# A change to a kernel

A Trainium2 kernel in raw Bass. Each change is traced through the code before it is run; then its result is given, and at the end why.

## The inputs

From the reference program:

~~~python
D_MODEL = 1024
BATCH = 1
SEQ = 256
DEPTH = 2
DEC_BATCH = 1
DEC_SEQ = 256
PAST_LEN = 128
N_EVEN = (DEPTH + 1) // 2
N_ODD = DEPTH // 2
ALPHA = (2.0 * DEPTH) ** 0.25
BETA = (8.0 * DEPTH) ** -0.25
LN_EPS = 1e-5
D_FF = 2816
CONV_W = 4
CONV_PAD_LEFT = 2
ML_WIDTH = D_MODEL
ML_HEADS = 4
ML_DH = ML_WIDTH // ML_HEADS
ML_QKV_BLOCK = 4
ML_NBLK = ML_WIDTH // ML_QKV_BLOCK
ML_CHUNK = 128
LRU_WIDTH = D_MODEL
LRU_BLOCKS = 16
LRU_BDIM = LRU_WIDTH // LRU_BLOCKS
LRU_C = 8.0
HG_HEADS = 8
HG_DH = 128
HG_WIDTH = HG_HEADS * HG_DH
HG_CHUNK = 16
RET_HEADS = 4
RET_DK = 256
RET_DV = 256
RET_QK_WIDTH = RET_HEADS * RET_DK
RET_WIDTH = RET_HEADS * RET_DV
RET_CHUNK = 128
ROPE_BASE = 10000.0
EVEN_SIZES = [ML_WIDTH, ML_WIDTH, LRU_WIDTH, LRU_WIDTH]
ODD_SIZES = [HG_WIDTH] * 5 + [RET_QK_WIDTH, RET_QK_WIDTH, RET_WIDTH, RET_WIDTH]
EVEN_IN = sum(EVEN_SIZES)
ODD_IN = sum(ODD_SIZES)
kernel_name = 'hybrid_bidir_mlstm_rglru_hgrn2_retnet_encoder'
~~~

The reference program's inputs, by name, type and shape:

~~~text
x_prompt: float32 [1, 256, 1024]
x_sample: float32 [1, 256, 1024]
ffn_a_w_in: float32 [2, 1024, 5632]
ffn_a_w_out: float32 [2, 2816, 1024]
ffn_b_w_in: float32 [2, 1024, 5632]
ffn_b_w_out: float32 [2, 2816, 1024]
ln_g: float32 [2, 3, 1024]
ln_b: float32 [2, 3, 1024]
ev_w_in: float32 [1, 1024, 4096]
ev_w_out: float32 [1, 2048, 1024]
ml_conv_w: float32 [1, 4, 1024]
ml_conv_b: float32 [1, 1024]
ml_wq: float32 [1, 256, 4, 4]
ml_wk: float32 [1, 256, 4, 4]
ml_wv: float32 [1, 256, 4, 4]
ml_w_ig: float32 [1, 2, 3072, 4]
ml_b_ig: float32 [1, 2, 4]
ml_w_fg: float32 [1, 2, 3072, 4]
ml_b_fg: float32 [1, 2, 4]
ml_norm_g: float32 [1, 1024]
lru_conv_w: float32 [1, 4, 1024]
lru_conv_b: float32 [1, 1024]
lru_w_a: float32 [1, 2, 16, 64, 64]
lru_b_a: float32 [1, 2, 1024]
lru_w_x: float32 [1, 2, 16, 64, 64]
lru_b_x: float32 [1, 2, 1024]
lru_lambda: float32 [1, 2, 1024]
od_w_in: float32 [1, 1024, 9216]
od_w_out: float32 [1, 2048, 1024]
hg_lb_logits: float32 [2, 1024]
hg_norm_g: float32 [1, 1024]
ret_norm_g: float32 [1, 1024]
~~~

## The kernel

This version passes the check below. Parts that the changes do not touch are left out, as marked.

~~~python
from contextlib import ExitStack
import concourse.bass as bass
import numpy as np
from concourse import mybir
F32 = mybir.dt.float32
F32R = mybir.dt.float32r
U8 = mybir.dt.uint8
ALU = mybir.AluOpType
ACT = mybir.ActivationFunctionType
P = 128
SEQS, L = 2, 256
T = SEQS * L
SB = L // P
NB = SEQS * SB
D = 1024
KD = D // P
FF = 2816
FT = FF // P
KH = FT // 2
# ... lines 20 to 22 left out
IN_SLOTS, OUT_SLOTS = 2 * FT, 2 * KD
EV_SLOTS, OD_SLOTS = 5 * KD, 10 * KD
NH = 4
HT = 2
HG = 8
LEVELS = 7
BY_ACT = (0, 1, 3, 4, 6, 7)
LOW_DVE = (4, 7)
PAD = 3
VEC = {}
for _name, _n in (("ln_g", 6 * KD), ("ln_b", 6 * KD), ("ml_cw", 4 * KD), ("ml_cb", KD), ("ml_g", KD),
                  ("lru_cw", 4 * KD), ("lru_cb", KD), ("b_a", 2 * KD), ("b_x", 2 * KD), ("lam", 2 * KD),
                  ("lb", 2 * KD), ("hg_g", KD), ("ret_g", KD)):
    VEC[_name] = sum(n for _, n in VEC.values()), _n
NV = sum(n for _, n in VEC.values())
CON = {}
for _name, _n in (("ident", P), ("mean_d", P), ("mean_256", P), ("mean_128", P), ("ones", P),
                  ("tri", 2 * L), ("bd", 32)):
    CON[_name] = sum(n for _, n in CON.values()), _n
NC = sum(n for _, n in CON.values())
NO = 2 * L + NH * 3 * P
def build(nc, a):
    off = [(nc.sbuf_base + 63) // 64 * 64]
    def at(name, shape, dt, where):
        return nc.alloc_sbuf_tensor_at(name, shape, dt, offset=where)
# ... lines 48 to 52 left out
    def sb(name, shape, dt=F32, area=off):
        t = at("sb_" + name, shape, dt, area[0])
        area[0] += size(shape, dt)
        assert area[0] <= nc.sbuf_usable_end, (name, area[0], nc.sbuf_usable_end)
        return t
    w4 = sb("w4", [P, 3, KD, 4])
    wg = sb("wg", [P, 3 * KD, 4, NH])
    off[0] = (off[0] + 511) // 512 * 512
    x = sb("x", [P, KD, T])
    xh = sb("xh", [P, KD, T], F32R)
    xl = sb("xl", [P, KD, T], F32R)
# ... lines 64 to 69 stand in the diff
    gb = sb("gb", [NH, 4])
    sel = sb("sel", [NH, NH, P])
    sp = sb("sp", [P, 3, 2 * KD])
# ... lines 73 to 78 stand in the diff
    negM = sb("negM", [NH, 2, T], F32, ev_area)
    thr = sb("thr", [NH, 2, T], F32, ev_area)
    free = (max(odd_area[0], ev_area[0]) + 511) // 512 * 512
    fa = [free]
    hh = sb("hh", [P, FT, T], F32R, fa)
    hl = sb("hl", [P, FT, T], F32R, fa)
    sg = sb("sg", [P, 2, T], F32, fa)
    hf = sb("hf", [P, 2, T], F32, fa)
    lt = at("sb_lt", [P, 4, T], F32, fa[0] - 4 * T * 4)
    mask_f = at("sb_mask_f", [P, LEVELS, P], F32, fa[0] - LEVELS * P * 4)
    ma = [free]
    yhA = sb("yhA", [P, KD, T], F32R, ma)
    ylA = sb("ylA", [P, KD, T], F32R, ma)
    yB = ma[0]
    yhB = sb("yhB", [P, KD, T], F32R, ma)
    ylB = sb("ylB", [P, KD, T], F32R, ma)
    q_all = at("sb_q_all", [P, KD, T], F32, free)
    k_all = at("sb_k_all", [P, KD, T], F32, free + KD * T * 4)
# ... lines 97 to 103 left out
    bd = sb("bd", [P, 3, P], F32, e0)
    assert e0[0] <= ev_area[0]
    e1 = [va[0]]
    gf = at("sb_gf", [NH, 2, T], F32, ev_area[0] - 2 * T * 4)
# ... lines 108 to 127 left out
    gst = at("sb_gst", [P, KD, T], F32, yB + KD * T * 4)
    vst = at("sb_vst", [P, KD, NB, P], F32, yB)
# ... lines 130 to 134 left out
    KQ = sb("KQ", [P, 2, 2, T], F32, ha)
# ... lines 136 to 143 left out
    rv, hrs, hsq = hi_, ks, ho
# ... lines 145 to 154 left out
    def cn(name):
        o, n = CON[name]
        return con[:, o:o + n]
    def vc(name, i, n=1):
        return vec[:, bass.ds(VEC[name][0] + i, n)]
    ident, tri = cn("ident"), cn("tri")
# ... lines 161 to 170 left out
    with ExitStack() as ctx:
        ps = ctx.enter_context(nc.psum_tensor("ps", [P, 8, T], F32))
        def sem(name):
            return ctx.enter_context(nc.semaphore("s_" + name))
        const_in, odd_in, out_done = sem("const_in"), sem("odd_in"), sem("out_done")
        x_in = [sem(f"x_in{k}") for k in range(KD)]
        raw_in, bd_in = [sem("raw_in0"), sem("raw_in1")], sem("bd_in")
        hi_done, lo_done, w_used = sem("hi_done"), sem("lo_done"), sem("w_used")
# ... lines 179 to 184 stand in the diff
        scaled = sem("scaled")
        silu_done, glu_done, h_done = sem("silu_done"), sem("glu_done"), sem("h_done")
        um_zero, u_ev, c_lin, c_done, bd_done = sem("um_zero"), sem("u_ev"), sem("c_lin"), sem("c_done"), sem("bd_done")
        q_mm, k_mm, v_mm, q_ev, k_ev, v_ev = (sem(n) for n in ("q_mm", "k_mm", "v_mm", "q_ev", "k_ev", "v_ev"))
        vt_mm, vt_ev, gates_mm, gtok_ev, rows_mm = (sem(n) for n in ("vt_mm", "vt_ev", "gates_mm", "gtok_ev", "rows_mm"))
        rows_a, g_done, marg_done, thr_done, gT_mm, gT_ev = (
            sem(n) for n in ("rows_a", "g_done", "marg_done", "thr_done", "gT_mm", "gT_ev"))
        mb_mm, part_in, qk_mm, t_done, e_done, s_done = (
            sem(n) for n in ("mb_mm", "part_in", "qk_mm", "t_done", "e_done", "s_done"))
        den_mm, abs_done, dmax_done, att_done, z_done = (
            sem(n) for n in ("den_mm", "abs_done", "dmax_done", "att_done", "z_done"))
        pv_mm, hv_done, hmean_mm, hcen_done, hsq_done = (
            sem(n) for n in ("pv_mm", "hv_done", "hmean_mm", "hcen_done", "hsq_done"))
        hvar_mm, hvar_in, hrstd_done = sem("hvar_mm"), sem("hvar_in"), sem("hrstd_done")
        mix_done = sem("mix_done")
        lzero, lu_ev, lx_done, lg_mm, gelu_done, lt_done = (
            sem(n) for n in ("lzero", "lu_ev", "lx_done", "lg_mm", "gelu_done", "lt_done"))
        la_done, lw_done, lsq_done, lix_done = (
            sem(n) for n in ("la_done", "lw_done", "lsq_done", "lix_done"))
        a_sig, a_i, a_q, a_kq, a_g, a_vt_mm, a_vt = (
            sem(n) for n in ("a_sig", "a_i", "a_q", "a_kq", "a_g", "a_vt_mm", "a_vt"))
        a_diag_mm, a_diag, a_cp, a_lv_mm, a_up, a_pred = (
            sem(n) for n in ("a_diag_mm", "a_diag", "a_cp", "a_lv_mm", "a_up", "a_pred"))
        a_off_mm, a_off, a_pv, a_sq, a_var, a_vin, a_rstd = (
            sem(n) for n in ("a_off_mm", "a_off", "a_pv", "a_sq", "a_var", "a_vin", "a_rstd"))
        r_q, r_k, rv_ev, rg_ev, rvt_mm, rvt_ev, rqk_mm, ratt_done, rz_ev, rz_done = (
            sem(n) for n in ("r_q", "r_k", "rv_ev", "rg_ev", "rvt_mm", "rvt_ev", "rqk_mm", "ratt_done", "rz_ev",
                             "rz_done"))
        kinds = ["ffn", "even", "ffn", "ffn", "odd", "ffn"]
        own = {"ffn": IN_SLOTS, "even": EV_SLOTS, "odd": OD_SLOTS}
        outs = {"ffn": OUT_SLOTS, "even": KD, "odd": KD}
        stages = []
        for kind in kinds:
            n0 = sum(own[k] + outs[k] for k, _, _ in stages)
            stages.append((kind, n0, sum(k == "ffn" for k, _, _ in stages)))
        MIX_EVEN, MIX_ODD = NH + KD, HG + NH
        EV_U, EV_M, EV_G = (lambda t: 3 * t), (lambda t: 3 * t + 1), (lambda t: 3 * t + 2)
        EV_Z = {(0, 0): 24, (0, 1): 25, (1, 0): 30, (1, 1): 31, (2, 0): 34, (2, 1): 35, (3, 0): 36, (3, 1): 37}
        ROW_BANKS = (3, 4, 5, 7)
# ... lines 224 to 232 left out
        class Slot:
            def __init__(self, n0, i, per, j):
                self.half, self.par = n0 // 2 + (per // 2) * i + j // 2, j % 2
                self.n = 2 * self.half + self.par
        block = ctx.enter_context(nc.Block())
        @block.sync
        def _(sync):
            def load(src, kt, sl):
                sync.wait_ge(hi_done, sl.n + 1)
                sync.wait_ge(lo_done, sl.n + 1)
                sync.dma_start(raw[:, sl.par, 0:kt * P], src).then_inc(raw_in[sl.par], 16)
            def stream(w, first, n, kt, n0, begun=False):
                if begun:
                    load(slot_of(w, first + 1), kt, Slot(n0, 0, 2, 1))
                with sync.Fori(int(begun), n // 2) as i:
                    for j in range(2):
                        load(slot_of(w, first + 2 * i + j), kt, Slot(n0, i, 2, j))
            def slot_of(w, n):
                return w[bass.ds(n, 1), :, :].rearrange("a p c -> (a p) c")
            load(slot_of(a["w_in"], 0), KD, Slot(0, 0, 2, 0))
            for k in range(KD):
                sync.dma_start(x[:, k, :], a["x_in"][k, :, :]).then_inc(x_in[k], 16)
            for kind, n0, fi in stages:
                if kind == "ffn":
                    stream(a["w_in"], fi * IN_SLOTS, IN_SLOTS, KD, n0, begun=n0 == 0)
                    stream(a["w_out"], fi * OUT_SLOTS, OUT_SLOTS, KH, n0 + IN_SLOTS)
                elif kind == "even":
                    for t in range(KD):
                        for j in (EV_U(t), EV_M(t), EV_G(t)):
                            load(slot_of(a["w_ev"], j), KD, Slot(n0, 0, 2, j))
# ... lines 263 to 271 left out
                    stream(a["w_evo"], 0, KD, KD, n0 + EV_SLOTS)
                else:
                    sync.wait_ge(mix_done, MIX_EVEN)
                    sync.dma_start(odc[:], a["odc"]).then_inc(odd_in, 16)
                    stream(a["w_od"], 0, OD_SLOTS, KD, n0)
                    stream(a["w_odo"], 0, KD, KD, n0 + OD_SLOTS)
# ... lines 278 to 280 left out
                    sync.wait_ge(x_act, len(BY_ACT) * (len(stages) - 1) + by_act)
                else:
                    sync.wait_ge(x_dve, (KD - len(BY_ACT)) * (len(stages) - 1) + k + 1 - by_act)
                sync.dma_start(a["out"][k, :, :], x[:, k, :]).then_inc(out_done, 16)
            sync.wait_ge(out_done, 16 * KD)
        @block.gpsimd
        def _(pool):
            pool.sem_inc(lo_done, 2)
            for t, name in ((con, "con"), (vec, "vec"), (mask_f, "pmask"), (w4, "w4"), (wg, "wg"), (gb, "gb"), (sel, "sel")):
                pool.dma_start(t[:], a[name]).then_inc(const_in, 16)
            def lo(kt, sl):
                pool.wait_ge(hi_done, sl.n + 3)
                n = kt * P
                pool.tensor_tensor(wl[:, sl.par, 0:n], raw[:, sl.par, 0:n], wh[:, sl.par, 0:n].bitcast(F32),
                                   ALU.subtract).then_inc(lo_done, 1)
            def los(n, kt, n0, last, begun=False):
                if begun:
                    lo(kt, Slot(n0, 0, 2, 2))
                with pool.Fori(int(begun), n // 2 - 1) as i:
                    for j in range(1, 3):
                        lo(kt, Slot(n0, i, 2, j))
                lo(kt, Slot(n0, n // 2 - 1, 2, 1))
                if last:
                    lo(last, Slot(n0, n // 2 - 1, 2, 2))
            def low_of_x(n):
                for k in range(KD):
                    if k not in LOW_DVE:
                        pool.wait_ge(xh_done, KD * n + k + 1)
                        pool.tensor_tensor(xl[:, k, :], x[:, k, :], xh[:, k, :].bitcast(F32),
                                           ALU.subtract).then_inc(xl_pool, 1)
            lo(KD, Slot(0, 0, 2, 0))
            low_of_x(0)
            lo(KD, Slot(0, 0, 2, 1))
            for st, (kind, n0, fi) in enumerate(stages):
                more = st < len(stages) - 1
                if kind == "ffn":
                    los(IN_SLOTS, KD, n0, KH, begun=True)
                    los(OUT_SLOTS, KH, n0 + IN_SLOTS, KD if more else 0)
                elif kind == "even":
                    los(EV_SLOTS, KD, n0, KD, begun=True)
                    los(KD, KD, n0 + EV_SLOTS, KD if more else 0)
                else:
                    los(OD_SLOTS, KD, n0, KD, begun=True)
                    los(KD, KD, n0 + OD_SLOTS, KD if more else 0)
                if more:
                    lo(KD, Slot(stages[st + 1][1], 0, 2, 1))
                    low_of_x(st + 1)
        @block.tensor
        def _(pe):
            pe.sem_inc(w_used, 2)
            def proj(bank, kt, sl, rh, rl, start=True, stop=True, ks=None):
                first, end = ks or (0, kt)
# ... lines 333 to 336 left out
                for k in range(first, end):
# ... lines 338 to 340 left out
                    mm = pe.matmul(out, w_h, rl(k), start=False, stop=stop and k == kt - 1)
                if end == kt:
                    mm.then_inc(w_used, 1)
            def of_x(bank, sl, fresh=None, ks=None):
                def x_h(k):
                    if fresh is not None:
                        pe.wait_ge(xh_done, KD * fresh + k + 1)
                    return xh[:, k, :]
# ... lines 349 to 354 left out
            def ffn_in(fi, n0, st):
                with pe.Fori(0, FT // 2) as i:
                    for b in range(2):
                        pe.wait_ge(glu_done, FT * fi + 2 * i + b + 1)
                        of_x(2 * b, Slot(n0, i, 4, 2 * b), st if b == 0 else None)
                        of_x(2 * b + 1, Slot(n0, i, 4, 2 * b + 1))
            def out_phase(ln, n0, kt, parts, second_half=None):
                per = len(parts)
                def tiles(i, first=False):
                    for b in range(2):
                        pe.wait_ge(y_done, KD * ln + 2 * i + b + 1)
                        for kh, (rh, rl) in enumerate(parts):
                            if first and b == 0 and kh == 1:
                                pe.wait_ge(*second_half)
                            if first and per == 1:
                                proj(4 + b, kt, Slot(n0, i, 2, b), rh(b == 0), rl, ks=(0, KD - HT))
                            else:
                                proj(4 + b, kt, Slot(n0, i, 2 * per, per * b + kh), rh(False), rl,
                                     start=kh == 0, stop=kh == per - 1)
                    if first and per == 1:
                        rh, rl = parts[0]
# ... lines 376 to 385 stand in the diff
                pe.matmul(ps[:, 6, :], cn("mean_d"), lt[:, 0, :], start=True, stop=False)
                pe.wait_ge(sq_done, (KD - 1) * ln + KD - 2)
                pe.matmul(ps[:, 7, :], cn("mean_d"), lt[:, 1, :], start=True, stop=False)
                pe.wait_ge(y_done, KD * (ln + 1) + 2)
                pe.matmul(ps[:, 6, :], cn("mean_d"), x[:, KD - 1, :], start=False, stop=True).then_inc(mean_mm, 1)
                pe.wait_ge(sq_done, (KD - 1) * (ln + 1))
                pe.matmul(ps[:, 7, :], cn("mean_d"), lt[:, 2, :], start=False, stop=True).then_inc(var_mm, 1)
            def head_mean(c, bank, src, banked):
                pe.wait_ge(hv_done, c + 1)
                banked()
                for z in range(HT):
                    mm = pe.matmul(ps[:, bank, :], cn("mean_256"), src[:, z, :], start=z == 0, stop=z == HT - 1)
                mm.then_inc(hmean_mm, 1)
            def head_var(c, bank, src):
                pe.wait_ge(hsq_done, c + 1)
                for z in range(HT):
                    mm = pe.matmul(ps[:, bank, :], cn("mean_256"), src(z), start=z == 0, stop=z == HT - 1)
                mm.then_inc(hvar_mm, 1)
            def even(n0, st):
                def sl(j):
                    return Slot(n0, 0, 2, j)
                def gates_and_vt(m):
# ... lines 408 to 410 left out
                    for part, src in enumerate((q_all[:, m, :], k_all[:, m, :], vf[:])):
                        for b in range(NB):
                            first, last = m == 0 and part == 0 and b == 0, m == KD - 1 and part == 2
                            mm = pe.matmul(ps[:, 6, b * 4 * NH:(b + 1) * 4 * NH], src[:, b * P:(b + 1) * P],
                                           wg[:, part * KD + m, :, :].rearrange("p y h -> p (y h)"),
                                           start=first, stop=last, skip_group_check=True)
                    if m == KD - 1:
                        mm.then_inc(gates_mm, 1)
                    pe.wait_ge(lt_done, 4 * m + 4)
                    for b in range(NB):
                        mm = pe.transpose(ps[:, 7, b * P:(b + 1) * P], vf[:, b * P:(b + 1) * P], ident)
                    mm.then_inc(vt_mm, 1)
                for t in range(KD):
# ... lines 424 to 447 left out
                    pe.matmul(ps[:, bq, :], bd[:, 0, :], cc[:], start=True, stop=True).then_inc(q_mm, 1)
                    pe.wait_ge(u_ev, t + 1)
                    pe.matmul(ps[:, bk, :], bd[:, 1, :], cc[:], start=True, stop=True).then_inc(k_mm, 1)
                    pe.wait_ge(lt_done, 4 * t + 1)
                    pe.matmul(ps[:, bv, :], bd[:, 2, :], um[:, :, 2:2 + L], start=True, stop=True).then_inc(v_mm, 1)
                gates_and_vt(KD - 1)
                pe.wait_ge(gtok_ev, 1)
                for y in range(4):
                    if y == 3:
                        pe.wait_ge(vt_ev, KD)
                    for b in range(NB):
                        mm = pe.transpose(ps[0:NH, ROW_BANKS[y], b * P:(b + 1) * P], gtok[:, b, y, :], ident)
                    mm.then_inc(rows_mm, 1)
# ... lines 461 to 463 left out
                for d in range(2):
                    for b in range(NB):
                        o = (d * NB + b) * NH
                        mm = pe.transpose(ps[:, 4, o:o + NH], gi[:, d, b * P:(b + 1) * P], ident[0:NH, 0:NH])
                mm.then_inc(gT_mm, 1)
                def keys_queries(h):
                    for q in range(SEQS):
                        for sb_ in range(SB):
                            for z in range(HT):
                                o = q * L + sb_ * P
                                mm = pe.matmul(ps[:, 6 + q, sb_ * L:(sb_ + 1) * L], k_all[:, HT * h + z, o:o + P],
                                               q_all[:, HT * h + z, q * L:(q + 1) * L],
                                               start=z == 0, stop=z == HT - 1)
                    mm.then_inc(qk_mm, 1)
# ... lines 478 to 485 left out
                for h in range(NH):
# ... lines 487 to 491 left out
                    for d in range(2):
                        pe.matmul(ps[:, 2 + d, :], sel[:, h, :], negM[:, d, :], start=True, stop=True).then_inc(mb_mm, 1)
# ... lines 494 to 512 left out
                    for d, E in enumerate((Ef, Eb)):
                        pe.wait_ge(s_done, 2 * h + d + 1)
                        for q in range(SEQS):
                            pe.matmul(ps[:, 2 + d, q * L:(q + 1) * L], cn("ones"), E[:, q, 0:L], start=True, stop=False)
                            o = q * L + (P if d == 0 else 0)
                            mm = pe.matmul(ps[:, 2 + d, o:o + P], cn("ones"), E[:, q, L:L + P], start=False, stop=True)
                        mm.then_inc(den_mm, 1)
# ... lines 520 to 541 left out
                    for z in range(HT):
                        for q in range(SEQS):
                            for sb_ in range(SB):
                                o = (HT * h + z) * P
                                mm = pe.matmul(ps[:, 2 + z, q * L:(q + 1) * L], vT[:, q * SB + sb_, o:o + P],
                                               att[:, q, sb_, :], start=sb_ == 0, stop=sb_ == SB - 1)
                    mm.then_inc(pv_mm, 1)
# ... lines 549 to 557 left out
            def odd(n0, st):
                def sl(j):
                    return Slot(n0, 0, 2, j)
                for m in range(5):
                    of_x(m, sl(m), st if m == 0 else None)
                def turn_i(h):
                    pe.wait_ge(a_i, h + 1)
                    for b_ in range(NB):
                        mm = pe.transpose(ps[:, 3, b_ * P:(b_ + 1) * P], hi_[:, b_ * P:(b_ + 1) * P], ident)
                    mm.then_inc(a_vt_mm, 1)
                def variance(h):
                    pe.wait_ge(a_sq, h + 1)
                    pe.matmul(ps[:, 3 if h < HG - 1 else 6, :], cn("mean_128"), hsq[:], start=True,
                              stop=True).then_inc(a_var, 1)
                def mix(h):
                    last = h == HG - 1
                    def nxt(k, *ks):
                        of_x(k, sl(od_next(h, k)), ks=ks or None)
                    def value(*ks):
                        of_x(4, sl(od_slot(h, 1)), ks=ks)
                    def gate(*ks):
                        of_x(3, sl(od_slot(h, 3)), ks=ks)
                    def turn_v():
                        pe.wait_ge(rv_ev, h + 1)
                        for b_ in range(NB):
                            mm = pe.transpose(ps[:, 4, b_ * P:(b_ + 1) * P], rv[:, b_ * P:(b_ + 1) * P], ident)
                        mm.then_inc(rvt_mm, 1)
                    pe.wait_ge(a_q, h + 1)
                    nxt(0)
# ... lines 587 to 591 left out
                    for b_ in range(NB):
                        c = slice(b_ * P, (b_ + 1) * P)
                        mm = pe.matmul(ps[:, 5, c], ks[:, c], hq[:, c], start=True, stop=True)
                    mm.then_inc(a_diag_mm, 1)
                    for l in range(LEVELS):
                        pe.wait_ge(a_cp, LEVELS * h + l + 1)
                        if l == 0:
                            pe.wait_ge(a_pred, LEVELS * h)
                        elif l == 1:
                            pe.wait_ge(a_diag, h + 1)
                        else:
                            pe.wait_ge(a_pred, LEVELS * h + l - 1)
                        for b_ in range(NB):
                            c = slice(b_ * P, (b_ + 1) * P)
                            mm = pe.matmul(ps[:, 6 - l % 2, c], KQ[:, l % 2, 0, c], KQ[:, l % 2, 1, c],
                                           start=True, stop=True)
                        mm.then_inc(a_lv_mm, 1)
# ... lines 609 to 644 left out
                    pe.wait_ge(a_up, LEVELS * h + LEVELS)
                    pe.wait_ge(a_pred, LEVELS * h + LEVELS - 1)
                    for q in range(SEQS):
                        c0, c1 = slice(q * L, q * L + P), slice(q * L + P, q * L + L)
                        pe.matmul(ps[:, 5, c0], Lo[:, 0, c0], Up[:, 1, c1], start=True, stop=True)
                        mm = pe.matmul(ps[:, 5, c1], Up[:, 0, c1], Lo[:, 1, c0], start=True, stop=True)
                    mm.then_inc(a_off_mm, 1)
# ... lines 652 to 654 left out
                    pe.wait_ge(a_pred, LEVELS * h + LEVELS)
                    pe.wait_ge(mix_done, MIX_EVEN + h)
                    for q in range(SEQS):
                        for tb in range(SB):
                            for sb_ in range(SB):
                                o = q * L + tb * P
                                mm = pe.matmul(ps[:, 7, o:o + P], hvt[:, q * SB + sb_, :],
                                               hat[:, int(sb_ != tb), q * SB + sb_, :], start=sb_ == 0, stop=sb_ == SB - 1)
                    mm.then_inc(a_pv, 1)
# ... lines 664 to 669 left out
                def scores(r, bank):
                    for q in range(SEQS):
                        for sb_ in range(SB):
                            for z in range(HT):
                                o = q * L + sb_ * P
                                mm = pe.matmul(ps[:, bank + q, sb_ * L:(sb_ + 1) * L], rk[:, r % 2, z, o:o + P],
                                               rq[:, r % 2, z, q * L:(q + 1) * L], start=z == 0, stop=z == HT - 1)
                    mm.then_inc(rqk_mm, 1)
                def values(r, bank):
                    pe.wait_ge(ratt_done, r + 1)
                    for z in range(HT):
                        for q in range(SEQS):
                            for sb_ in range(SB):
                                mm = pe.matmul(ps[:, bank + z, q * L:(q + 1) * L], vst[:, HT * r + z, q * SB + sb_, :],
                                               ratt[:, q, sb_, :], start=sb_ == 0, stop=sb_ == SB - 1)
                    mm.then_inc(pv_mm, 1)
# ... lines 686 to 691 left out
                pe.wait_ge(rvt_ev, HG)
                scores(0, 4)
                of_x(1, sl(od_ret(0, 1)))
                pe.wait_ge(mix_done, MIX_EVEN + HG)
# ... lines 696 to 703 left out
                for r in range(1, NH):
                    c, more = NH + r, r < NH - 1
# ... lines 706 to 709 left out
                    if more:
# ... lines 711 to 715 left out
                    if more:
# ... lines 717 to 719 left out
                    if more:
# ... lines 721 to 725 left out
                    if more:
# ... lines 727 to 729 left out
                        early_out(r, 1)
            mixed = 0
            for st, (kind, n0, fi) in enumerate(stages):
                if kind == "ffn":
# ... lines 734 to 739 stand in the diff
                        (lambda fresh: lambda k: hh[:, KH + k, :], lambda k: hl[:, KH + k, :])],
                        (h_done, FT * (fi + 1)))
                else:
                    (even if kind == "even" else odd)(n0, st)
# ... lines 744 to 755 left out
                    out_phase(st, n0 + own[kind], KD, [(y, lambda k: y_l[:, k, :])])
        @block.scalar
        def _(act):
            def split(kt, sl):
                act.wait_ge(raw_in[sl.par], 16 * (sl.half + 1))
                act.wait_ge(w_used, sl.n + 1)
                act.activation(wh[:, sl.par, 0:kt * P], raw[:, sl.par, 0:kt * P], ACT.Copy).then_inc(hi_done, 1)
            def ln_and_exp():
# ... lines 764 to 770 stand in the diff
                    split(after, Slot(n0, i, 4, 2 * b + 2))
                    used(Slot(n0, i, 4, 2 * b))
                    act.wait_ge(glu_done, FT * fi + 2 * i + b + 1)
                    act.activation(sg[:, b, :], ps[:, 2 * b, :], ACT.Silu).then_inc(silu_done, 1)
                tile(0, 0, KD, begun=True)
                tile(0, 1, KD)
                with act.Fori(1, FT // 2 - 1) as i:
                    tile(i, 0, KD)
# ... lines 779 to 787 stand in the diff
                if nxt:
                    split(KD, Slot(n0, n // 2 - 1, 2, 2))
            def layer_norm(ln):
                ln_and_exp()
                if ln < len(stages) - 1:
                    split(KD, Slot(stages[ln + 1][1], 0, 2, 1))
                act.wait_ge(mean_mm, 2 * ln + 2)
                act.activation(lt[:, 0, :], ps[:, 6, :], ACT.Square).then_inc(msq_done, 1)
                act.wait_ge(var_in, ln + 1)
                act.activation(lt[:, 1, :], lt[:, 3, :], ACT.Ln).then_inc(rstd_done, 1)
                act.wait_ge(rstd_done, 2 * ln + 1)
                act.activation(ps[:, 7, :], lt[:, 1, :], ACT.Exp, scale=-0.5).then_inc(rstd_done, 1)
                for k in range(KD):
                    if k in BY_ACT:
                        act.wait_ge(scaled, KD * ln + k + 1)
                        act.activation(x[:, k, :], x[:, k, :], ACT.Identity,
                                       bias=vc("ln_b", ln * KD + k)).then_inc(x_act, 1)
                    if ln < len(stages) - 1:
                        if k in BY_ACT:
                            act.wait_ge(x_act, len(BY_ACT) * ln + sum(m <= k for m in BY_ACT))
                        else:
                            act.wait_ge(x_dve, (KD - len(BY_ACT)) * ln + sum(m not in BY_ACT for m in range(k + 1)))
                        act.activation(xh[:, k, :], x[:, k, :], ACT.Copy).then_inc(xh_done, 1)
# ... lines 811 to 819 left out
            def even(n0):
                def sl(j):
                    return Slot(n0, 0, 2, j)
                def v_turned(m):
                    act.wait_ge(vt_mm, m + 1)
                    act.activation(vT[:, :, m * P:(m + 1) * P], blocks(ps[:, 7, :]), ACT.Copy).then_inc(vt_ev, 1)
# ... lines 826 to 842 left out
                for t in range(KD):
# ... lines 844 to 848 left out
                    act.activation(lum[:, :, 2:2 + L], seqs(ps[:, 1, :]), ACT.Copy).then_inc(lu_ev, 1)
# ... lines 850 to 861 left out
                    act.activation(um[:, :, 2:2 + L], seqs(ps[:, 0, :]), ACT.Copy).then_inc(u_ev, 1)
# ... lines 863 to 875 left out
                    act.activation(q_all[:, t, :], ps[:, QKV_BANKS[0], :], ACT.Copy).then_inc(q_ev, 1)
                    act.wait_ge(k_mm, t + 1)
                    act.activation(k_all[:, t, :], ps[:, QKV_BANKS[1], :], ACT.Copy, scale=1.0 / 16.0).then_inc(k_ev, 1)
# ... lines 879 to 881 left out
                    act.activation(vf[:], ps[:, QKV_BANKS[2], :], ACT.Copy).then_inc(v_ev, 1)
# ... lines 883 to 885 left out
                act.activation(gtok[:].rearrange("p b y h -> p (b y h)"), ps[:, 6, 0:NB * 4 * NH],
                               ACT.Copy).then_inc(gtok_ev, 1)
# ... lines 888 to 891 left out
                for d in range(2):
                    act.wait_ge(rows_mm, 2 * d + 2)
                    act.activation(gi[:, d, :], ps[0:NH, ROW_BANKS[2 * d], :], ACT.Identity,
                                   bias=gb[:, 2 * d:2 * d + 1]).then_inc(rows_a, 1)
                    act.activation(gf[:, d, :], ps[0:NH, ROW_BANKS[2 * d + 1], :], ACT.Identity,
                                   bias=gb[:, 2 * d + 1:2 * d + 2]).then_inc(rows_a, 1)
# ... lines 898 to 906 left out
                act.activation(gT[:].rearrange("p d b h -> p (d b h)"), ps[:, 4, 0:2 * NB * NH],
                               ACT.Copy).then_inc(gT_ev, 1)
# ... lines 909 to 918 left out
                for h in range(NH):
# ... lines 920 to 940 left out
                    act.activation(hv[:], ps[:, 2:4, :], ACT.Copy).then_inc(hv_done, 1)
# ... lines 942 to 947 left out
            def odd(n0):
# ... lines 949 to 954 left out
                def value(h):
# ... lines 956 to 958 left out
                    act.activation(hi_[:], ps[:, 3, :], ACT.Copy).then_inc(a_i, 1)
# ... lines 960 to 976 left out
                def mix(h):
# ... lines 978 to 980 left out
                    act.activation(hvt[:], blocks(ps[:, 3, :]), ACT.Copy).then_inc(a_vt, 1)
                    for l in range(LEVELS):
                        if l == 0:
                            act.wait_ge(a_kq, h + 1)
                        else:
                            act.wait_ge(a_up, LEVELS * h + l)
                        if l >= 2:
                            act.wait_ge(a_lv_mm, LEVELS * h + l - 1)
                        KQ_l = KQ[:, l % 2, :, :]
                        act.activation(halves(KQ_l, 1 << l)[0], halves(Lo[:], 1 << l)[0], ACT.Copy)
                        act.activation(halves(KQ_l, 1 << l)[1], halves(Up[:], 1 << l)[1], ACT.Copy).then_inc(a_cp, 1)
                        if l == 0:
                            ahead(od_slot(h, 0))
                        elif l == 2:
                            ahead(od_slot(h, 1))
                            act.activation(rv[:], ps[:, 4, :], ACT.Copy).then_inc(rv_ev, 1)
# ... lines 997 to 1000 left out
                        elif l == 4:
                            ahead(od_slot(h, 3))
                            act.activation(gst[:, h, :], ps[:, 3, :], ACT.Copy).then_inc(rg_ev, 1)
                            act.wait_ge(rvt_mm, h + 1)
                            act.activation(vst[:, h, :, :], blocks(ps[:, 4, :]), ACT.Copy).then_inc(rvt_ev, 1)
# ... lines 1006 to 1017 left out
                    act.activation(hat[:, 1, :, :], blocks(ps[:, 5, :]), ACT.Copy).then_inc(a_off, 1)
                    if h < HG - 1:
# ... lines 1020 to 1025 left out
                    act.activation(hsq[:], ps[:, 7, :], ACT.Square).then_inc(a_sq, 1)
                front(0)
                value(0)
                for h in range(HG):
                    mix(h)
                root(HG - 1)
                def ret(r):
                    c, more = NH + r, r < NH - 1
                    act.wait_ge(mix_done, MIX_EVEN + HG + r)
# ... lines 1035 to 1039 left out
                    act.activation(rhv[:], ps[:, 6:8, :] if r == 0 else ps[:, 4:6, :], ACT.Copy).then_inc(hv_done, 1)
                    if more:
                        ahead(od_ret(r, 2 if r == 0 else 1))
                    head_square(c, rhv, rq[:, r % 2, :, :])
                    if more:
                        ahead(od_ret(r, 3 if r == 0 else 2))
                    head_rstd(c, rrec[:])
                    if more:
# ... lines 1048 to 1052 left out
                    ret(r)
            act.sem_inc(hi_done, 2)
            split(KD, Slot(0, 0, 2, 0))
            for k in range(KD):
                act.wait_ge(x_in[k], 16)
# ... lines 1058 to 1063 stand in the diff
            act.activation(sp[:, 1, :], sp[:, 1, :], ACT.Exp, scale=-1.0).then_inc(prep_a, 1)
            act.wait_ge(prep_a, 2)
            act.activation(sp[:, 1, :], sp[:, 1, :], ACT.Ln, bias=1.0).then_inc(prep_a, 1)
            act.wait_ge(prep_d, 1)
            act.activation(lb[:, 0:2, :], lb[:, 0:2, :], ACT.Exp).then_inc(prep_a, 1)
# ... lines 1069 to 1081 stand in the diff
            steps = [0]
            def step(ins, n=None):
                steps[0] += 1
                ins.then_inc(step_done, 1)
                dve.wait_ge(step_done, steps[0] + loop[0])
            loop = [0]
            class passes:
                def __init__(self, var, n, per):
                    self.var, self.n, self.per = var, n, per
                def __enter__(self):
                    loop[0], self.at = self.per * self.var, steps[0]
                def __exit__(self, *_):
                    assert steps[0] - self.at == self.per, (steps[0] - self.at, self.per)
                    steps[0] += self.per * (self.n - 1)
                    loop[0] = 0
            def ffn(fi, n0):
                n_ = FT // 2
                with dve.Fori(0, n_) as i, passes(i, n_, 2):
                    for b in range(2):
                        j = 2 * i + b
                        dve.wait_ge(silu_done, FT * fi + j + 1)
                        dve.wait_ge(w_used, Slot(n0, i, 4, 2 * b + 1).n + 3)
                        dve.scalar_tensor_tensor(hf[:, b, :], sg[:, b, :], 0.5, ps[:, 2 * b + 1, :], ALU.mult,
                                                 ALU.mult).then_inc(glu_done, 1)
                        dve.wait_ge(glu_done, FT * fi + j + 3)
                        hh_j = hh[:, bass.ds(j, 1), :].rearrange("p a t -> p (a t)")
                        step(dve.tensor_copy(hh_j, hf[:, b, :]))
                        dve.tensor_tensor(hl[:, bass.ds(j, 1), :].rearrange("p a t -> p (a t)"), hf[:, b, :],
                                          hh_j.bitcast(F32), ALU.subtract).then_inc(h_done, 1)
            def residual(ln, n0, per):
                S, Q, sq = (lt[:, k, :] for k in range(3))
                c = ps[:, 6, :]
                def done(i, k):
                    return Slot(n0, i, 2 * per, per * (k + 1) - 1).n + 3
                for k in range(2):
                    dve.wait_ge(w_used, done(0, k))
                    if per == 2:
                        ins = dve.scalar_tensor_tensor(x[:, k, :], x[:, k, :], ALPHA, ps[:, 4 + k, :], ALU.mult, ALU.add)
                    else:
                        ins = dve.tensor_tensor(x[:, k, :], x[:, k, :], ps[:, 4 + k, :], ALU.add)
                    ins.then_inc(y_done, 1)
                dve.wait_ge(mean_mm, 2 * ln + 1)
                dve.tensor_tensor(x[:, 0, :], x[:, 0, :], c, ALU.subtract)
                step(dve.tensor_tensor(x[:, 1, :], x[:, 1, :], c, ALU.subtract))
                dve.tensor_tensor(S, x[:, 0, :], x[:, 1, :], ALU.add).then_inc(sum_done, 1)
                dve.tensor_tensor(sq, x[:, 0, :], x[:, 0, :], ALU.mult)
                step(dve.tensor_tensor(Q, x[:, 1, :], x[:, 1, :], ALU.mult))
                dve.tensor_tensor(Q, Q, sq, ALU.add).then_inc(sq_done, 1)
                def from_c(x_k):
                    if per == 2:
                        return dve.scalar_tensor_tensor(x_k, x_k, ALPHA, c, ALU.mult, ALU.subtract)
                    return dve.tensor_tensor(x_k, x_k, c, ALU.subtract)
                def add(x_k, b, used):
                    dve.wait_ge(w_used, used)
                    dve.tensor_tensor(x_k, x_k, ps[:, 4 + b, :], ALU.add).then_inc(y_done, 1)
                def sums(x_k, k):
                    dve.wait_ge(y_done, KD * ln + k + 3)
                    dve.wait_ge(sum_done, (KD - 2) * ln + k - 1)
                    dve.tensor_tensor(S, S, x_k, ALU.add).then_inc(sum_done, 1)
                    dve.wait_ge(sq_done, (KD - 1) * ln + k - 1)
# ... lines 1142 to 1144 left out
                with dve.Fori(0, n_) as i, passes(i, n_, 4):
# ... lines 1146 to 1157 left out
                dve.wait_ge(y_done, KD * (ln + 1) + 2)
                dve.wait_ge(sq_done, (KD - 1) * ln + KD - 2)
                dve.tensor_tensor(sq, x[:, last, :], x[:, last, :], ALU.mult).then_inc(sq_done, 1)
            def layer_norm(ln):
                def sub(k):
                    dve.tensor_tensor(x[:, k, :], x[:, k, :], ps[:, 6, :], ALU.subtract).then_inc(sub_done, 1)
                def shift(k):
                    dve.wait_ge(scaled, KD * ln + k + 1)
                    dve.tensor_scalar(x[:, k, :], x[:, k, :], vc("ln_b", ln * KD + k), None,
                                      ALU.add).then_inc(x_dve, 1)
                dve.wait_ge(msq_done, ln + 1)
                sub(0)
                dve.wait_ge(var_mm, ln + 1)
# ... lines 1171 to 1174 left out
                dve.wait_ge(rstd_done, 2 * ln + 2)
                for k in range(KD):
                    dve.wait_ge(sub_done, KD * ln + k + 1)
# ... lines 1178 to 1189 left out
                dve.wait_ge(scaled, KD * (ln + 1))
            def low_of_x(n, k):
                dve.wait_ge(xh_done, KD * n + k + 1)
                dve.tensor_tensor(xl[:, k, :], x[:, k, :], xh[:, k, :].bitcast(F32), ALU.subtract).then_inc(xl_dve, 1)
# ... lines 1194 to 1222 left out
            def even(n0):
# ... lines 1224 to 1282 left out
                ones = cn("ones")[0:NH, 0:1].to_broadcast([NH, L])
# ... lines 1284 to 1291 left out
                def early_out(f, bank):
                    dve.wait_ge(w_used, Slot(n0, 0, 2, EV_F[f]).n + 3)
# ... lines 1294 to 1345 left out
            def odd(n0):
# ... lines 1347 to 1363 left out
                def variance(h):
                    dve.wait_ge(a_var, h + 1)
                    dve.tensor_scalar(hrs[:], ps[:, 3 if h < HG - 1 else 6, :], EPS, None, ALU.add).then_inc(a_vin, 1)
# ... lines 1367 to 1373 left out
                def mix(h):
                    def pred(l):
                        dve.wait_ge(a_lv_mm, LEVELS * h + l + 1)
                        dve.copy_predicated(hat[:, 0, :, :], pmask[:, l, None, :].to_broadcast([P, NB, P]),
                                            blocks(ps[:, 6 - l % 2, :])).then_inc(a_pred, 1)
                        dve.wait_ge(a_pred, LEVELS * h + l + 1)
                    for l in range(LEVELS):
                        B, cur, nxt_ = 1 << l, (TA, TB)[l % 2], (TB, TA)[l % 2]
                        n = T // B
                        dve.wait_ge(a_cp, LEVELS * h + l + 1)
# ... lines 1384 to 1390 left out
                        if l == 0:
# ... lines 1392 to 1394 left out
                            dve.tensor_tensor(hat[:, 0, :, :], blocks(ps[:, 5, :]),
                                              ident[:, None, :].to_broadcast([P, NB, P]), ALU.mult).then_inc(a_diag, 1)
# ... lines 1397 to 1409 left out
                def rope(r, bank, dst, done, j):
                    dve.wait_ge(w_used, Slot(n0, 0, 2, j).n + 3)
# ... lines 1412 to 1419 left out
                def early_out(r, z):
                    dve.wait_ge(w_used, Slot(n0, 0, 2, od_ret(r, 4 + z) if r < NH - 1 else od_ret(r, z)).n + 3)
# ... lines 1422 to 1425 left out
                dve.wait_ge(a_off_mm, HG)
                rope(0, 0, rq, r_q, od_next(HG - 1, 1))
                variance(HG - 1)
                rope(0, 2, rk, r_k, od_next(HG - 1, 3))
                out_of(HG - 1)
                def ret(r):
                    c, more = NH + r, r < NH - 1
                    dve.wait_ge(rqk_mm, r + 1)
                    for st in range(SB):
                        o = 2 * L + 3 * P * r + P * (1 - st)
                        at = 4 if r == 0 else 6
                        ins = dve.tensor_tensor(ratt[:, :, st, :], ps[:, at:at + 2, st * L:(st + 1) * L],
# ... lines 1438 to 1441 left out
                    if more:
# ... lines 1443 to 1448 left out
                    if more:
                        rope(r + 1, 2, rk, r_k, od_ret(r, 3))
                        early_out(r, 0)
                    early_out(r, 1)
                for r in range(NH):
                    ret(r)
            dve.sem_inc(glu_done, 2)
            for k in LOW_DVE:
                low_of_x(0, k)
            dve.sem_inc(y_done, 2)
            dve.wait_ge(const_in, 16 * 7)
            l0, l1 = vc("lb", 0, KD), vc("lb", KD, KD)
            step(dve.tensor_tensor(lb[:, 2, :], l0, l1, ALU.max))
            dve.tensor_copy(pmask[:], mask_f[:])
            dve.tensor_tensor(lb[:, 0, :], l0, lb[:, 2, :], ALU.subtract)
            dve.tensor_tensor(lb[:, 1, :], l1, lb[:, 2, :], ALU.subtract).then_inc(prep_d, 1)
            dve.tensor_scalar(hbias[:], vec[:, bass.ds(VEC["b_a"][0], 4 * KD)], 0.5, None, ALU.mult)
            dve.wait_ge(prep_a, 3)
# ... lines 1467 to 1475 left out
            for st, (kind, n0, fi) in enumerate(stages):
                if kind == "ffn":
                    ffn(fi, n0)
# ... lines 1479 to 1482 left out
                residual(st, n0 + own[kind], outs[kind] // KD)
                layer_norm(st)
def _host_constants():
    s, t = np.arange(P)[:, None], np.arange(P)[None, :]
    con = np.zeros((P, NC), np.float32)
    def put(name, v):
        o, n = CON[name]
        con[:, o:o + n] = v
    put("ident", s == t)
    put("mean_d", 1.0 / D)
    put("mean_256", 1.0 / (HT * P))
    put("mean_128", 1.0 / P)
    put("ones", 1.0)
    tri = np.zeros((P, 2 * L), np.float32)
    tri[:, 0:P][s > t] = -1e30
    tri[:, L + P:][s < t] = -1e30
    put("tri", tri)
    put("bd", np.arange(P)[:, None] // 4 == np.arange(32)[None, :])
    pmask = np.zeros((P, LEVELS, P), np.float32)
    for l in range(LEVELS):
        pmask[:, l, :] = (s >> (l + 1) == t >> (l + 1)) & (s >> l != t >> l)
    sel = np.zeros((NH, NH, P), np.float32)
# ... lines 1505 to 1518 left out
def _layout(v):
# ... lines 1520 to 1527 left out
    ffn = [(v["ffn_a_w_in"][0], v["ffn_a_w_out"][0]), (v["ffn_b_w_in"][0], v["ffn_b_w_out"][0]),
# ... lines 1529 to 1545 left out
    f, at = odo[0::2], 5 + 7 * HG - 1
    od = np.concatenate([od[:at]] + [w for r in range(NH) for w in (od[at + 4 * r:at + 4 * r + 4], f[2 * r:2 * r + 2])])
    every = list(range(KD))
    con, pmask, sel, odc = _host_constants()
    vec = np.concatenate([cols(v[n]) for n in (
        "ln_g", "ln_b", "ml_conv_w", "ml_conv_b", "ml_norm_g", "lru_conv_w", "lru_conv_b", "lru_b_a", "lru_b_x",
        "lru_lambda", "hg_lb_logits", "hg_norm_g", "ret_norm_g")], 1)
    w4 = np.stack([v[n].reshape(KD, P, 4) for n in ("ml_wq", "ml_wk", "ml_wv")]).transpose(2, 0, 1, 3)
    wg = np.stack([v["ml_w_ig"][0, 0], v["ml_w_fg"][0, 0], v["ml_w_ig"][0, 1], v["ml_w_fg"][0, 1]], 1)
    gb = np.stack([v["ml_b_ig"][0, 0], v["ml_b_fg"][0, 0], v["ml_b_ig"][0, 1], v["ml_b_fg"][0, 1]], 1)
# ... lines 1556 to 1577 left out
~~~

## The check

Each version is built for the chip and then run in the instruction-level simulator with its race detector on. The run must end, and the outputs must be finite and agree with the reference within bounds. A version can fail by a data race, a semaphore race, a deadlock, NaN or inf, wrong values, a read of memory that it has not written, or a refusal by the build. The simulator fills memory that was never written with NaN and refuses most reads of bytes that still belong to an earlier tile. The race detector takes semaphore waits and drains, with what follows from them, as order. Queue order serves between TensorE's matmuls and transposes, except in the row-tile case below; on another engine it does not order a compute instruction's write after an earlier compute instruction's read, whatever the distance. It also counts as data races, when nothing orders them, two engines on one PSUM bank and 32-partition quadrant, reads included; two matmuls from different row tiles of one tiling mode into one bank and quadrant; and two Pool instructions in which different Q7 cores both read or both write the same 16 partitions, the cores being counted from each operand's start partition. A wait on an engine's compute instruction covers its earlier compute instructions. Most reads of SBUF or PSUM bytes last written under another tensor's name are refused, padding included.

## Change 1, to the kernel above

~~~diff
--- before.py
+++ after.py
@@ -64,6 +64,7 @@
     raw = sb("raw", [P, 2, KH * P])
     wh = sb("wh", [P, 2, KH * P], F32R)
     wl = sb("wl", [P, 2, KH * P], F32R)
+    con_at = off[0]
     con = sb("con", [P, NC])
     vec = sb("vec", [P, NV])
     pmask = sb("pmask", [P, LEVELS, P], U8)
@@ -73,6 +74,7 @@
     hbias = sb("hbias", [P, 4 * KD])
     lb = sb("lb", [P, 3, KD])
     gT = sb("gT", [P, 2, NB, NH])
+    mean_r = at("sb_mean_r", [P, P], F32R, con_at + 4 * CON["mean_128"][0])
     odd_area = [off[0]]
     odc = sb("odc", [P, NO], F32, odd_area)
     ev_area = [off[0]]
@@ -179,6 +181,7 @@
         prep_d, prep_a = sem("prep_d"), sem("prep_a")
         step_done = sem("step_done")
         y_done, mean_mm, sum_done, sq_done = sem("y_done"), sem("mean_mm"), sem("sum_done"), sem("sq_done")
+        centre_in, mean_r_in = sem("centre_in"), sem("mean_r_in")
         var_mm, var_in, rstd_done = sem("var_mm"), sem("var_in"), sem("rstd_done")
         msq_done, sub_done = sem("msq_done"), sem("sub_done")
         x_dve, x_act, xh_done, xl_pool, xl_dve = (sem(n) for n in ("x_dve", "x_act", "xh_done", "xl_pool", "xl_dve"))
@@ -376,10 +379,9 @@
                         for b in range(2):
                             proj(4 + b, kt, Slot(n0, i, 2, b), rh(b == 0), rl, ks=(KD - HT, KD))
                 tiles(0, first=True)
-                for k in range(2):
-                    pe.wait_ge(y_done, KD * ln + k + 3)
-                    mm = pe.matmul(ps[:, 6, :], cn("mean_256"), x[:, k, :], start=k == 0, stop=k == 1)
-                mm.then_inc(mean_mm, 1)
+                pe.wait_ge(centre_in, ln + 1)
+                pe.matmul(ps[:, 6, :], mean_r[:], xh[:, 0, :], start=True,
+                          stop=True).then_inc(mean_mm, 1)
                 with pe.Fori(1, KD // 2) as i:
                     tiles(i)
                 pe.wait_ge(sum_done, (KD - 2) * (ln + 1))
@@ -734,6 +736,7 @@
                     ffn_in(fi, n0, st)
                     if st == 0:
                         pe.wait_ge(const_in, 16 * 7)
+                        pe.wait_ge(mean_r_in, 1)
                     pe.wait_ge(h_done, FT * fi + KH)
                     out_phase(st, n0 + IN_SLOTS, KH, [
                         (lambda fresh: lambda k: hh[:, k, :], lambda k: hl[:, k, :]),
@@ -764,7 +767,7 @@
                 act.preload_act_table_set("natural_log_exp_and_others")
             def used(sl):
                 act.wait_ge(w_used, sl.n + 3)
-            def ffn(fi, n0, nxt):
+            def ffn(fi, n0, nxt, ln):
                 def tile(i, b, after, begun=False):
                     if not begun:
                         split(KD, Slot(n0, i, 4, 2 * b + 1))
@@ -779,9 +782,14 @@
                     tile(i, 1, KD)
                 tile(FT // 2 - 1, 0, KD)
                 tile(FT // 2 - 1, 1, KH)
-                out_splits(n0 + IN_SLOTS, KH, nxt)
-            def out_splits(n0, kt, nxt, n=OUT_SLOTS):
-                with act.Fori(0, n // 2 - 1) as i:
+                out_splits(n0 + IN_SLOTS, KH, nxt, ln)
+            def out_splits(n0, kt, nxt, ln, n=OUT_SLOTS):
+                for j in range(1, 5):
+                    split(kt, Slot(n0, 0, 2, j))
+                    if j == n // KD + 1:
+                        act.wait_ge(y_done, KD * ln + 3)
+                        act.activation(xh[:, 0, :], x[:, 0, :], ACT.Copy).then_inc(centre_in, 1)
+                with act.Fori(2, n // 2 - 1) as i:
                     split(kt, Slot(n0, i, 2, 1))
                     split(kt, Slot(n0, i, 2, 2))
                 split(kt, Slot(n0, n // 2 - 1, 2, 1))
@@ -1058,6 +1066,7 @@
                 act.activation(xh[:, k, :], x[:, k, :], ACT.Copy).then_inc(xh_done, 1)
             split(KD, Slot(0, 0, 2, 1))
             act.wait_ge(const_in, 16 * 7)
+            act.activation(mean_r[:], cn("mean_128"), ACT.Copy).then_inc(mean_r_in, 1)
             lam = vc("lam", 0, 2 * KD)
             act.activation(sp[:, 1, :], lam, ACT.Abs).then_inc(prep_a, 1)
             act.wait_ge(prep_a, 1)
@@ -1069,13 +1078,13 @@
             for st, (kind, n0, fi) in enumerate(stages):
                 more = st < len(stages) - 1
                 if kind == "ffn":
-                    ffn(fi, n0, more)
+                    ffn(fi, n0, more, st)
                 elif kind == "even":
                     even(n0)
-                    out_splits(n0 + EV_SLOTS, KD, more, KD)
+                    out_splits(n0 + EV_SLOTS, KD, more, st, KD)
                 else:
                     odd(n0)
-                    out_splits(n0 + OD_SLOTS, KD, more, KD)
+                    out_splits(n0 + OD_SLOTS, KD, more, st, KD)
                 layer_norm(st)
         @block.vector
         def _(dve):
~~~

### Trace

1. Hunks in order.
 - `con_at = off[0]` records the byte offset of `con`.
 - `mean_r = at("sb_mean_r", [P, P], F32R, con_at + 4 * CON["mean_128"][0])` adds a second tensor name inside `con`.
 - Semaphores `centre_in` and `mean_r_in` are added.
 - In `out_phase`, two fp32 matmuls of `cn("mean_256")` with x[:, 0..1] into bank 6 become one F32R matmul of `mean_r` with `xh[:, 0, :]`, behind `centre_in`.
 - PE at st == 0 gains `pe.wait_ge(mean_r_in, 1)`.
 - ACT `ffn` and `out_splits` gain `ln`. Slots 1 to 4 are unrolled, a copy of x[:, 0, :] to xh[:, 0, :] goes in after one of them, and the Fori starts at 2.
 - ACT writes `mean_r` once at start-up.
 - The callers pass `st`.

2. Address of `mean_r`. `CON` lists ident, mean_d, mean_256, mean_128 at 128 columns each, so mean_128 starts at column 384, byte 1536 of `con`. `sb` places `con` at area[0], which is `con_at`. The width is 128 * 4 = 512 bytes, so `mean_r` covers exactly the mean_128 columns. No space is added.

3. First write of `mean_r`. ACT runs `act.wait_ge(const_in, 16 * 7)`, then `act.activation(mean_r[:], cn("mean_128"), ACT.Copy).then_inc(mean_r_in, 1)`. The input was last written by the `con` DMA under the name `con`, so this read is good. Input and output are the same bytes, element for element, in one instruction of equal element size, so no shifted overlap arises. The value 1/128 is a power of two and survives rounding to F32R. PE waits for `mean_r_in` before the first out phase, and that covers all later ones.

4. Slot order on ACT. The old Fori gave slots 2i+1, 2i+2 for i = 0, 1, ..., n//2 - 2. The new code has `Slot(n0, 0, 2, j)` for j = 1..4: half n0//2 + 0, 1, 1, 2 and par 1, 0, 1, 0, so slots n0+1 to n0+4. With n = 16 the Fori runs i = 2..6, giving slots 5 to 14, then 15. With n = 8 it runs i = 2 only, slots 5 and 6, then 7. Nothing is skipped or repeated.

5. Can the new ACT wait block for ever in an FFN? n = 16 gives j == 3. `y_done` starts at 2 and gains 8 per stage, so KD*ln + 3 is met by the first add of stage ln, for x[:, 0, :]. That add waits for `done(0, 0)` = slot 1 + 3, meaning slots 0 and 1 used. Both were split earlier, and `split(3)` itself waits for slot 1. PE may be waiting on `second_half`, but h_done comes from DVE's `ffn`, which is already fed by finished SiLUs. The wait closes.

6. The same for even and odd: n = 8 gives j == 2. Slot 0 and slot 1 are split before that. PE runs k = 0..5 of both, then k = 6, 7 of both, and increments `w_used`. DVE's `done(0, 0)` is slot 0 + 3. `split(2)` needs slot 0 used, already required. ACT then waits for y_done, and PE needs nothing further from ACT for slots 0 and 1. After `centre_in`, PE issues the mean, DVE passes `mean_mm` 2*ln + 1 and goes on. No cycle shows.

7. Does the copy race on x[:, 0, :]? The y_done wait orders it after DVE's add. DVE's next write of that slice, the subtract of `c`, waits for `mean_mm`, which PE increments after `centre_in` ln + 1. The copy's completion therefore precedes the subtract.

8. Does the copy race on xh[:, 0, :]? In an FFN stage PE's input reads of xh precede the out-phase matmuls, whose `w_used` DVE awaited before y_done. The Trainium skill's tensor engine page states that matmuls start and complete in program order, so those reads are over. Pool's read of xh[:, 0, :] for xl precedes PE's use of xl, whose wait is in the omitted lines of `of_x`. Whether the mixer's `y` uses xh's bytes is in omitted lines, so nothing is concluded from it. The later write in ACT's `layer_norm` waits for `mean_mm` 2*ln + 2, after the centre matmul.

9. Operands and bank 6. Both matmul operands are F32R, 128 partitions, 512 output columns: one bank. `start=True, stop=True` makes a complete group, and the later mean_d group opens with its own start. The bank is read as `c` by DVE until the sums finish; PE waits for `sum_done` (KD - 2)(ln + 1) before writing it again. Unchanged.

10. Values of the centre. Formerly c was the mean over 256 rows, now the mean over 128 rows of a rounded block. It is subtracted from every block: k = 0, 1 by the subtract, the others by `from_c`. A shift common to all features vanishes when `layer_norm` subtracts the mean_d mean. The true variance does not depend on it either. In FFN stages the first two blocks receive ALPHA*x + out before the centre, so the copied data has the right scale. No wrong value follows.

11. Who else reads the bytes of `mean_r`? In `odd`, `variance(h)` issues `pe.matmul(ps[:, 3 if h < HG - 1 else 6, :], cn("mean_128"), hsq[:], start=True, stop=True)`. `cn` returns `con[:, o:o + n]`, so this reads columns 384 to 511 under the name `con`. Is there a later write under `con` that restores ownership? The printed code writes `con` only in Pool's start-up DMA list. ACT's `mean_r` copy waits for all seven of those DMAs, so it is the last writer, under `sb_mean_r`. The DMA of `odc` goes to another tensor, placed after `gT`. The bits are equal, but the check refuses most reads of bytes last written under another tensor's name. The read is reached at stage 4, h = 0, on every schedule.

12. Do earlier stages meet the same refusal? mean_d, mean_256, ones, ident, tri and bd occupy other columns. `head_mean` and `head_var` in the even stage use mean_256, at columns 256 to 383, still owned by `con`. The lines that read mean_d take columns 128 to 255. So stages 0 to 3 run through, as far as the printed lines show.

13. Weighing. The unrolled slots, the two new semaphores, the xh copy and the centre value hold on the printed lines. The certain fault is the HGRN2 variance matmul in the odd stage, reading mean_128 through `con` after its bytes passed to `sb_mean_r`. The forecast is a refused read of bytes that belong to another tensor.

Verdict before the run: it reads memory that it has not written, or goes out of bounds (chance of passing: 6 in 100).

### Result

The version failed with a data race.

~~~text
RaceCondition: Single-core race (core 0)
READ(sb_x_51) without proper synchronization with prior op WRITE(sb_x_51) which is DVE instruction #83, but this READ is only synchronized with DVE instructions through #82.
Prior Instruction I-10028 : DVE TensorScalarPtr wait:S[s_w_used]>=50 out=[dt.float32@sb_x_51_set+512:[[4096, 128], [1, 512]]] in=[dt.float32@sb_x_51_set+512:[[4096, 128], [1, 512]], 1.4142135623730951, dt.float32@ps_set+2560:[[4096, 128], [1, 512]]] op0=AluOpType.mult reverse0=False op1=AluOpType.add reverse1=False apply_transpose=False is_tensor_scalar_addr=False is_scalar_tensor_tensor=True is_tensor_tensor_scan=False negate_second_output=False  update:S[s_y_done]++1
Current Instruction I-10031 : DVE TensorTensor out=[dt.float32@sb_x_51_set+512:[[4096, 128], [1, 512]]] in=[dt.float32@sb_x_51_set+512:[[4096, 128], [1, 512]], dt.float32@ps_set+3072:[[4096, 128], [1, 512]]] op=AluOpType.subtract  update:S[s_step_done]++1
~~~

## Trying a fix

The message names stage 0: I-10028 adds into x[:, 1, :] after `w_used` 50, which is slot 44 + 3 plus 3, and I-10031 subtracts `c` there. DVE is covered only through #82, the add for x[:, 0, :]. Formerly PE waited for `y_done` KD * ln + 4 before `mean_mm`, so `mean_mm` also covered the second add. Now ACT waits for `y_done` KD * ln + 3, and `centre_in` replaces PE's waits. A repair must order the second add before the subtract; a DVE wait for KD * ln + 4 does so and leaves ACT's early copy alone. Separately, as step 11 found, `variance` reads mean_128 through `con` after `sb_mean_r` took those bytes; it has to read through `mean_r`.

~~~diff
--- before.py
+++ after.py
@@ -570,5 +570,5 @@
                 def variance(h):
                     pe.wait_ge(a_sq, h + 1)
-                    pe.matmul(ps[:, 3 if h < HG - 1 else 6, :], cn("mean_128"), hsq[:], start=True,
+                    pe.matmul(ps[:, 3 if h < HG - 1 else 6, :], mean_r[:].bitcast(F32), hsq[:], start=True,
                               stop=True).then_inc(a_var, 1)
                 def mix(h):
@@ -1130,4 +1130,5 @@
                         ins = dve.tensor_tensor(x[:, k, :], x[:, k, :], ps[:, 4 + k, :], ALU.add)
                     ins.then_inc(y_done, 1)
+                dve.wait_ge(y_done, KD * ln + 4)
                 dve.wait_ge(mean_mm, 2 * ln + 1)
                 dve.tensor_tensor(x[:, 0, :], x[:, 0, :], c, ALU.subtract)
~~~

`y_done` starts at 2, so KD * ln + 4 counts exactly the two adds just issued, and the wait cannot block. It covers x[:, 1, :], while `mean_mm` still covers the first add and ACT's copy. The bitcast keeps an fp32 matmul with the exact value 1/128 under the owning name. What remains open is a left-out reader of mean_128, or mixer outputs that share the bytes of `xh`; the printed layout makes both unlikely. Chance of passing: 84 in 100.

The patched version passed the check.

The run confirms the two edits together: the check passed, though the patched version was not run on a chip. The added wait cures the race. It also puts the subtract of x[:, 0, :] behind the second add, as PE's second wait did before the change. The `mean_r[:].bitcast(F32)` hunk was never tested alone, and no run showed the refusal that it removes. The forecast's remark on left-out readers and mixer outputs is a guess. No other printed place needs mending.

## Why change 1 failed

The deciding rule is from the message and the Trainium skill's VectorE page: queue order does not make a same-engine read-after-write safe. Before the change, PE's second wait ordered it through `mean_mm`. That page also measures that one intervening DVE op removes the stale read, and the subtract of x[:, 0, :] stands between. A chip would therefore likely be unharmed, though that is a measurement, not a guarantee (not run).

The trace in hindsight. What step 7 says of x[:, 0, :] holds, but it stopped too early. It asked only "Does the copy race on x[:, 0, :]?" and never followed x[:, 1, :], although step 1 had listed the fp32 matmuls of x[:, 0..1] as replaced. Step 6 looked at the `mean_mm` wait for blocking alone, and that part holds; no step asked which writes the wait still covered. Printed `residual` had no other wait between the second add and its subtract, and PE's `tiles(0)` waits reach only `KD * ln + 2`, met beforehand.

Step 12's "stages 0 to 3 run through" and step 13's claim that the two new semaphores hold are false: stage 0 fails. The name clash of step 11 was not reached by the failing run, so step 13's forecast of a refused read named the wrong failure. The patched version changed that read as well, so the refusal itself rests on the check's stated rule and the printed lines.

To carry over. When a change replaces an engine's waits with a narrower one, list every write the old waits covered, and check each later access, on any engine, that relied on them, the producing engine's own read-after-write included.
